# A change to a kernel

A Trainium2 kernel in raw Bass. Each change is traced through the code before it is run; then its result is given, and at the end why.

## The inputs

From the reference program:

~~~python
D_MODEL = 1024
BATCH = 1
SEQ = 1024
DEPTH = 2
N_A_LAYERS = (DEPTH + 1) // 2
N_B_LAYERS = DEPTH // 2
DEEPNORM_ALPHA = (2.0 * DEPTH) ** 0.25
DEEPNORM_BETA = (8.0 * DEPTH) ** -0.25
LN_EPS = 1e-5
RMS_EPS = 1e-5
GLA_HEADS = 4
GLA_DK_TOTAL = D_MODEL // 2
GLA_DV_TOTAL = D_MODEL
GLA_DK = GLA_DK_TOTAL // GLA_HEADS
GLA_DV = GLA_DV_TOTAL // GLA_HEADS
GLA_GATE_RANK = 16
GLA_GATE_TAU = 16.0
GLA_CHUNK = 64
GLA_IN = 2 * GLA_DK_TOTAL + 2 * GLA_DV_TOTAL + GLA_GATE_RANK
SWA_GROUPS = ((128, 1), (512, 4), (2048, 16))
SWA_N_GROUPS = len(SWA_GROUPS)
SWA_HEAD_DIM = 128
SWA_Q_HEADS = 8
SWA_KV_HEADS = 2
SWA_REP = SWA_Q_HEADS // SWA_KV_HEADS
SWA_OUT = SWA_Q_HEADS * SWA_HEAD_DIM
SWA_Q_TOTAL = SWA_N_GROUPS * SWA_OUT
SWA_IN = SWA_Q_TOTAL + SWA_OUT
SWA_KV_HALF = SWA_N_GROUPS * SWA_KV_HEADS * SWA_HEAD_DIM
SWA_KV_TOTAL = 2 * SWA_KV_HALF
SWA_BLOCK = 128
ROPE_THETA = 10000.0
N_MIXERS = 2
RMS_EPS_2 = 1e-6
Q_BLOCK = 128
MAX_POS_OFFSET = 4096
DA_HEADS = 8
def setup_inputs(seed=0):
    out = dict(first_inputs(seed))
    for name, value in second_inputs(seed + 1).items():
        if name != "x":
            out[name + "_2"] = value
    return out
def setup_inputs(seed=0):
    import zlib
    import numpy as np
    out = dict(_drawn_inputs(seed))
    spreads = {}
    factors = {'gla_w_a2': 2.706,
     'gla_b_a2': 6.492,
     'gla_norm_g': 8.0,
     'norm_g0_2': 6.451,
     'lam_q1_2': 7.681,
     'lam_k1_2': 5.957,
     'lam_q2_2': 5.891,
     'lam_k2_2': 8.0,
     'subln_g_2': 6.041,
     'ada_b1_2': 5.0,
     'norm_g1_2': 8.0,
     'q_a_norm_g_2': 8.0,
     'kv_a_norm_g_2': 8.0,
     'final_norm_g_2': 2.965}
    for name, (base, spread) in spreads.items():
        noise = np.random.default_rng([zlib.crc32(name.encode()), seed]).standard_normal(out[name].shape)
        drawn = base * np.exp(spread * noise) if base else spread * noise
        out[name] = __import__('jax').numpy.asarray(drawn.astype(out[name].dtype))
    for name, factor in factors.items():
        out[name] = (out[name] * factor).astype(out[name].dtype)
    return out
~~~

## The kernel

This version passes the check below. Parts that the changes do not touch are left out, as marked.

~~~python
import math
from collections import namedtuple
from contextlib import ExitStack
import numpy as np
import concourse.bass as bass
from concourse import mybir
F32 = mybir.dt.float32
F32R = mybir.dt.float32r
I32 = mybir.dt.int32
ALU = mybir.AluOpType
ACT = mybir.ActivationFunctionType
AX = mybir.AxisListType
P = 128
S = 1024
# ... lines 15 to 17 left out
HALF = 512
# ... lines 19 to 22 left out
GLA_HEADS, GLA_DK, GLA_DV, CHUNK, GLA_RANK, GLA_TAU = 4, 128, 256, 64, 16, 16.0
# ... lines 24 to 46 left out
        self.x_t, self.w_slots, self.vecs_in, self.ident_in, self.c_in, self.ada_t = (
            d[n] for n in ("x_t", "w_slots", "vecs_in", "ident_in", "c_in", "ada_t"))
# ... lines 49 to 53 left out
def semaphores(nc, prefix, names):
    return namedtuple("Semaphores", names)(*(nc.alloc_semaphore(prefix + n) for n in names))
def weight_stream(nc, g, block, name, per=2):
    lo, hi = FIRST[name] + 4, min(FIRST[name] + SLOTS[name] + 4, N_SLOTS)
    n_pairs = (hi - lo) // 2
    def loads(sp):
        if n_pairs <= 0:
            return
        with sp.Fori(0, n_pairs) as i:
            for u in range(2):
                sp.wait_ge(g.raw_free, i * 2 + (lo + u - 1))
                sp.dma_start(g.w_raw[:, u, :], g.w_slots[bass.ds(i * 2 + (lo + u), 1), :, :]
                             .rearrange("o p n -> (o p) n")).then_inc(g.raw_full[u], 16)
    return loads
def column_parts(n):
    return [slice(i * (S // n), (i + 1) * (S // n)) for i in range(n)]
def pool_product(nc, out, in0, in1, op):
    for c in column_parts(4):
        last = nc.gpsimd.tensor_tensor(out[:, c], in0[:, c], in1[:, c], op)
    return last
def pool_high(nc, out, raw):
    for c in column_parts(2):
        nc.gpsimd.tensor_scalar(out[:, c], raw[:, c], 1.0, 0.0, ALU.mult, ALU.add)
def split_slot(nc, pool, g, base, off):
    u = base % 2
    pool.wait_ge(g.raw_full[u], off * 8 + 16 * (base // 2 + 1))
    pool.wait_ge(g.slot_done, off + (base - 1))
    pool.sem_inc(g.split_begun, 1)
    pool_high(nc, g.w_hi[:, u, :], g.w_raw[:, u, :])
    pool.drain()
    pool_product(nc, g.w_lo[:, u, :], g.w_raw[:, u, :], g.w_hi[:, u, :], ALU.subtract)\
        .then_inc(g.w_ready, 1)
    pool.drain()
    pool.sem_inc(g.raw_free, 1)
# ... lines 88 to 93 left out
def project_half(nc, g, dst, u, half, x_hi, x_lo, k_tiles=range(KT), first_block=0, signal=None, weights=None):
    n = len(k_tiles)
    both_hi, both_lo = weights or (g.w_hi, g.w_lo)
    for j, k in enumerate(k_tiles):
        w_hi = both_hi[:, u, (first_block + j) * P:(first_block + j + 1) * P]
        w_lo = both_lo[:, u, (first_block + j) * P:(first_block + j + 1) * P]
        cols = slice(half * HALF, (half + 1) * HALF)
        nc.tensor.matmul(dst, w_hi, x_hi[:, k, cols], start=(j == 0), stop=False)
        nc.tensor.matmul(dst, w_hi, x_lo[:, k, cols], start=False, stop=False)
        mm = nc.tensor.matmul(dst, w_lo, x_hi[:, k, cols], start=False, stop=(j == n - 1))
    if signal is not None:
        mm.then_inc(signal, 1)
    return mm
def keep_busy(nc, g, spare, n):
    for _ in range(n):
        nc.tensor.matmul(spare[:, 0:P], g.ones[:, :], g.ones[:, :], start=True, stop=True)
def vec(g, name, j=0):
    return g.vecs[:, VEC[name] + j:VEC[name] + j + 1]
def vec_at(g, name, j):
    return g.vecs[:, bass.ds(j + VEC[name], 1)]
def gate_phase(nc, g):
    s0 = FIRST["gate"]
# ... lines 116 to 131 stand in the diff
                sp.wait_ge(g.raw_free, u + 1)
                sp.dma_start(g.w_raw[:, u, :], g.w_slots[2 + u]).then_inc(g.raw_full[u], 16)
            sp.wait_ge(g.raw_free, s0 + 3)
            sp.dma_start(g.w_raw[:, 0, :], g.w_slots[s0 + 4]).then_inc(g.raw_full[0], 16)
            sp.wait_ge(m.const_in, 32)
# ... lines 137 to 156 stand in the diff
                w = slice(k * P, (k + 1) * P)
                for half in range(2):
                    dst, cols = g.pj[:, 0, half * HALF:(half + 1) * HALF], slice(half * HALF, (half + 1) * HALF)
                    nc.tensor.matmul(dst, g.w_hi[:, 0, w], g.x_hi[:, k, cols], start=(k == 0), stop=False)
                    nc.tensor.matmul(dst, g.w_hi[:, 0, w], g.x_lo[:, k, cols], start=False, stop=False)
                    mm = nc.tensor.matmul(dst, g.w_lo[:, 0, w], g.x_hi[:, k, cols], start=False, stop=(k == KT - 1))
# ... lines 163 to 188 stand in the diff
def gate_banks(g, h):
    return g.pj[:, h, :] if h < 2 else g.at[:, (h - 2) * S:(h - 1) * S]
def gla_phase(nc, g):
    s0 = FIRST["gla"]
    N_ROWS = 48
    with ExitStack() as ctx:
        sb = lambda n, shape, dt=F32: ctx.enter_context(nc.sbuf_tensor(n, shape, dt))
        q_t, k_t, v_t = sb("gla_q", [P, S]), sb("gla_k", [P, S]), sb("gla_v_t", [P, S])
        v = sb("gla_v", [P, NT, GLA_DV])
        dd = sb("decays", [P, 2, S])
        mm_in = sb("level_operand", [P, 2, S])
        tmp = sb("masked", [P, S])
        att = sb("gla_att", [P, S])
        qe, kd_t = sb("decayed_q", [P, S]), sb("decayed_k_t", [P, S])
        kd = sb("decayed_k", [P, NT, P])
        dec = sb("chunk_decay", [P, CHUNKS])
        st = sb("state", [P, 4, GLA_DV])
        ada_row, dots = sb("ada_row", [P, D]), sb("ada_dots", [P, N_ROWS])
        rows, silu, c_row = (g.o_t[:, 6, :], ada_row[:, :]), g.o_t[:, 7, :], g.o_t[:, 3, :]
        turns, whole, ang = g.o_t[:, 3, :], g.o_t[:, 4, :], g.o_t[:, 5, :]
        pos = whole.bitcast(I32)
        row_in = [nc.alloc_semaphore(f"gla_row{u}") for u in range(2)]
        softplus = [dd[:, 0, :], dd[:, 1, :], mm_in[:, 0, :], mm_in[:, 1, :]]
        reset, low = att, tmp
        names = ("tables z_abs soft_ready gate_free act_evac exps subs level_ready level_done att_acc vt_done v_ready kdt_ready kd_done kd_ready "
                 "qe_ready th_ready ds_done st_ready o_done o_evac sq_ready ms_done rs_ready head_end eb_ready kde_ready ms_read "
                 "c_in c_tanh silu_ready row_used pos_in ang_ready sin_ready cos_ready rope_ready rope_out o_hi_ready o_lo_ready").split()
        m = semaphores(nc, "gla_", names)
        block = ctx.enter_context(nc.Block())
        NL = len(LEVELS) + 1
        DIAGONAL = NL - 1
        at = g.at
        PLACES = (("A", "B", "C", "D", "E"), ("A", "B", "C", "D", "E", *range(1, 8)), ("A", "B", "C", "D", "E", *range(1, 8)), ("A", "B", "C", "D"))
        DOTS_AT, count = {}, 0
        for h, places in enumerate(PLACES):
            for place in places:
                n = 2 if place in ("A", "B", "D", "E") else 1
                DOTS_AT[h, place] = range(count, count + n)
# ... lines 227 to 229 left out
        def _(sp):
            sp.dma_start(reset[:, :], g.reset_in).then_inc(m.tables, 16)
            sp.dma_start(g.level_mask[:, :, :], g.level_mask_in.rearrange("l p n -> p l n")).then_inc(m.tables, 16)
            sp.dma_start(c_row, g.c_in.broadcast_to([P, D])).then_inc(m.c_in, 16)
            sp.dma_start(pos, g.pos_in.broadcast_to([P, S])).then_inc(m.pos_in, 16)
            sp.wait_ge(g.raw_free, s0 + 2)
            sp.dma_start(g.w_raw[:, 1, :], g.w_slots[s0 + 3]).then_inc(g.raw_full[1], 16)
            weight_stream(nc, g, block, "gla")(sp)
        @block.tensor
        def _(pe):
            def start_slot(h, j):
                pe.wait_ge(g.w_ready, h * 6 + (s0 + j + 1))
                if j < 2:
                    pe.wait_ge(m.gate_free, h * 2 + (j + 1))
                else:
                    pe.wait_ge(m.act_evac, h * 4 + (j - 1))
            def half(j, k):
                dst = g.pj[:, j % 2, k * HALF:(k + 1) * HALF]
                project_half(nc, g, dst, j % 2, k, g.x_hi, g.x_lo, signal=g.slot_done if k else None)
            def eighth(q):
                dst, cols = g.pj[:, 0, q // 4 * HALF:(q // 4 + 1) * HALF], slice(q // 4 * HALF, (q // 4 + 1) * HALF)
                for k in (2 * (q % 4), 2 * (q % 4) + 1):
                    w = slice(k * P, (k + 1) * P)
                    nc.tensor.matmul(dst, g.w_hi[:, 0, w], g.x_hi[:, k, cols], start=(k == 0), stop=False)
                    nc.tensor.matmul(dst, g.w_hi[:, 0, w], g.x_lo[:, k, cols], start=False, stop=False)
                    mm = nc.tensor.matmul(dst, g.w_lo[:, 0, w], g.x_hi[:, k, cols], start=False, stop=(k == KT - 1))
                if q == 7:
                    mm.then_inc(g.slot_done, 1)
            def out_products(k):
                if k == 0:
                    pe.wait_ge(g.w_ready, s0 + GLA_HEADS * 6 + 2)
                    pe.wait_ge(m.gate_free, GLA_HEADS * 2 + 2)
# ... lines 262 to 269 left out
            def head(h, last):
                def level(n):
                    if n == DIAGONAL:
                        pe.wait_ge(m.act_evac, h * 4 + 2)
                        pe.wait_ge(m.head_end, h + 1)
                    else:
                        pe.wait_ge(m.level_ready, h * (NL - 1) + (n + 1))
                        pe.wait_ge(m.att_acc, h * NL + (n + 1))
# ... lines 278 to 284 left out
                    mm.then_inc(m.level_done, 1)
# ... lines 286 to 296 left out
                pe.wait_ge(m.act_evac, h * 4 + 3)
# ... lines 298 to 303 left out
                pe.wait_ge(m.act_evac, h * 4 + 4)
                pe.wait_ge(m.v_ready, h * 2 + 1)
# ... lines 306 to 313 left out
                pe.wait_ge(m.v_ready, h * 2 + 2)
                pe.wait_ge(m.kdt_ready, h + 1)
                transposes(kd_t, m.kd_done)
                pe.wait_ge(m.kd_ready, h + 1)
                pe.wait_ge(m.qe_ready, h + 1)
                pe.wait_ge(m.att_acc, h * NL + NL)
                for p in range(NT):
                    for c in (2 * p, 2 * p + 1):
                        if c == CHUNKS - 1:
                            continue
                        if c >= 2:
                            pe.wait_ge(m.st_ready, h * (CHUNKS - 1) + (c - 1))
                        r = slice(CHUNK * (c % 2), CHUNK * (c % 2) + CHUNK)
# ... lines 327 to 330 left out
                    for j in range(2):
# ... lines 332 to 334 left out
                        for c in (2 * p, 2 * p + 1):
                            if c == 0:
                                continue
# ... lines 338 to 351 left out
                    out_products(0)
                pe.wait_ge(m.sq_ready, h + 1)
                pe.wait_ge(m.st_ready, h * (CHUNKS - 1) + (CHUNKS - 1))
                for k in range(2):
                    for j in range(2):
                        mm = nc.tensor.matmul(at[:, S + k * HALF:S + (k + 1) * HALF], g.ones[:, :],
                                              mm_in[:, j, k * HALF:(k + 1) * HALF], start=(j == 0), stop=(j == 1))
                mm.then_inc(m.ms_done, 1)
                if not last:
                    half(1, 1)
                else:
# ... lines 363 to 368 stand in the diff
            with pe.Fori(0, GLA_HEADS - 1) as h:
                head(h, False)
            head(GLA_HEADS - 1, True)
        @block.scalar
        def _(act):
            act.sem_inc(m.ms_read, 1)
            for h in range(GLA_HEADS):
                nc.scalar.activation(softplus[h], gate_banks(g, h), ACT.Abs, bias=vec(g, "b_a2", h)).then_inc(m.z_abs, 1)
            nc.scalar.preload_act_table_set(LN_EXP)
            act.drain()
            for h in range(GLA_HEADS):
                nc.scalar.activation(softplus[h], softplus[h], ACT.Exp, scale=-1.0)
            act.drain()
            for h in range(GLA_HEADS):
                nc.scalar.activation(softplus[h], softplus[h], ACT.Ln, bias=vec(g, "one")).then_inc(m.soft_ready, 1)
            act.wait_ge(m.c_in, 16)
            nc.scalar.activation(silu, c_row, ACT.Tanh, scale=0.5).then_inc(m.c_tanh, 1)
            def load_row(r):
                if r < N_ROWS:
                    if r >= 2:
                        act.wait_ge(m.row_used, r - 1)
                    nc.scalar.dma_start(rows[r % 2], g.ada_t[r]).then_inc(row_in[r % 2], 16)
            for r in range(2):
                load_row(r)
            for h in range(GLA_HEADS):
# ... lines 394 to 396 left out
                def level_exp(n):
                    act.wait_ge(m.subs, h * (NL - 1) + (n + 1))
                    nc.scalar.activation(dd[:, n % 2, :], dd[:, n % 2, :], ACT.Exp, scale=1.0 / GLA_TAU).then_inc(m.exps, 1)
                act.wait_ge(g.slot_done, h * 6 + (s0 + 1))
                nc.scalar.activation(q_t[:, :], g.pj[:, 0, :], ACT.Copy, scale=GLA_DK ** -0.5).then_inc(m.act_evac, 1)
                act.wait_ge(g.slot_done, h * 6 + (s0 + 2))
                nc.scalar.copy(k_t[:, :], g.pj[:, 1, :]).then_inc(m.act_evac, 1)
# ... lines 404 to 413 left out
                nc.scalar.copy(v_t[:, :], g.pj[:, 0, :]).then_inc(m.act_evac, 1)
# ... lines 415 to 418 left out
                for j in range(2):
                    act.wait_ge(m.vt_done, h * 2 + (j + 1))
                    nc.scalar.copy(v[:, :, j * P:(j + 1) * P], at[:, S:2 * S].rearrange("p (t d) -> p t d", d=P))\
                        .then_inc(m.v_ready, 1)
                    if j == 0:
                        act.wait_ge(g.slot_done, h * 6 + (s0 + 4))
                        nc.scalar.copy(v_t[:, :], g.pj[:, 1, :]).then_inc(m.act_evac, 1)
# ... lines 426 to 428 left out
                nc.scalar.activation(kd_t[:, :], kd_t[:, :], ACT.Exp, scale=1.0 / GLA_TAU).then_inc(m.exps, 1)
# ... lines 430 to 439 left out
                act.wait_ge(m.kd_done, h + 1)
                nc.scalar.copy(kd[:, :, :], at[:, S:2 * S].rearrange("p (t d) -> p t d", d=P)).then_inc(m.kd_ready, 1)
                for p in range(NT):
                    act.wait_ge(m.o_done, h * NT + (p + 1))
                    src = at[:, (p % 2) * HALF:(p % 2) * HALF + 2 * P].rearrange("p (j s) -> p j s", s=P)
                    nc.scalar.copy(dd[:, :, p * P:(p + 1) * P], src).then_inc(m.o_evac, 1)
                    rows_behind(p)
                    if h == GLA_HEADS - 1 and p < GLA_EARLY:
                        act.wait_ge(m.head_end, GLA_HEADS)
                        nc.scalar.activation(g.x_hi[:, p, :], g.o_t[:, p, :], ACT.Copy, scale=0.5).then_inc(m.o_hi_ready, 1)
# ... lines 450 to 452 left out
                    elif h == 1 and p == 4:
                        nc.scalar.activation(ang, ang, ACT.Abs)
                        act.drain()
                        nc.scalar.activation(ang, ang, ACT.Sin, scale=-1.0, bias=vec(g, "half_pi")).then_inc(m.cos_ready, 1)
# ... lines 457 to 460 left out
                act.wait_ge(m.att_acc, h * NL + NL)
                nc.scalar.activation(tmp[:, :], at[:, S:2 * S], ACT.Ln, scale=1.0 / GLA_DV, bias=vec(g, "eps1")).then_inc(m.ms_read, 1)
# ... lines 463 to 465 left out
        def _(pool):
            split_slot(nc, pool, g, s0 + 1, 0)
            with pool.Fori(0, GLA_HEADS) as h:
                def level_operand(n):
                    w = LEVELS[n]
                    pool.wait_ge(m.exps, h * NL + (n + 1))
                    if n >= 2:
                        pool.wait_ge(m.level_done, h * NL + n)
# ... lines 474 to 476 left out
                    for r in (slice(0, half), slice(half, 2 * half)):
                        nc.gpsimd.tensor_tensor(o_[:, r, w // 2:], d_[:, r, w // 2:], q_[:, r, w // 2:], ALU.mult)
                    for r in (slice(0, half), slice(half, 2 * half)):
                        last = nc.gpsimd.tensor_tensor(o_[:, r, :w // 2], d_[:, r, :w // 2], k_[:, r, :w // 2], ALU.mult)
                    last.then_inc(m.level_ready, 1)
# ... lines 482 to 484 left out
                pool.wait_ge(m.act_evac, h * 4 + 2)
# ... lines 486 to 488 left out
                pool.wait_ge(m.eb_ready, h + 1)
                pool_product(nc, qe[:, :], qe[:, :], q_t[:, :], ALU.mult).then_inc(m.qe_ready, 1)
                for n in range(3, 5):
                    level_operand(n)
                split_slot(nc, pool, g, base + 3, h * 6)
                level_operand(5)
                pool.wait_ge(m.exps, h * NL + NL)
                pool_product(nc, kd_t[:, :], kd_t[:, :], k_t[:, :], ALU.mult).then_inc(m.kdt_ready, 1)
                split_slot(nc, pool, g, base + 4, h * 6)
                split_slot(nc, pool, g, base + 5, h * 6)
# ... lines 499 to 505 stand in the diff
            dve.drain()
            dve.wait_ge(m.tables, 32)
            for h in range(GLA_HEADS):
                dve.wait_ge(m.soft_ready, h + 1)
                nc.vector.tensor_tensor(low[:, :], g.b[:, h, :], softplus[h], ALU.subtract)
                dve.drain()
                nc.vector.tensor_tensor_scan(g.b[:, h, :], reset[:, :], low[:, :], 0.0, ALU.mult, ALU.add)
                dve.drain()
            dve.wait_ge(m.c_tanh, 1)
            nc.vector.scalar_tensor_tensor(out=silu, in0=silu, scalar=1.0, in1=c_row, op0=ALU.add, op1=ALU.mult).then_inc(m.silu_ready, 1)
            dve.drain()
            dve.sem_inc(m.head_end, 1)
            def angles(step):
                if step == 0:
# ... lines 520 to 522 left out
                    nc.vector.tensor_scalar(ang, ang, vec(g, "inv"), None, ALU.mult)
                elif step == 1:
                    nc.vector.tensor_scalar(turns, ang, 1.0 / (2 * math.pi), None, ALU.mult)
                    dve.drain()
                    nc.vector.tensor_scalar(whole, turns, ROUND, None, ALU.add)
                elif step == 2:
                    nc.vector.tensor_scalar(whole, whole, ROUND, None, ALU.subtract)
                    dve.drain()
                    nc.vector.scalar_tensor_tensor(out=ang, in0=whole, scalar=-TWO_PI[0], in1=ang, op0=ALU.mult, op1=ALU.add)
                elif step == 3:
                    nc.vector.scalar_tensor_tensor(out=ang, in0=whole, scalar=-TWO_PI[1], in1=ang, op0=ALU.mult, op1=ALU.add)
                    dve.drain()
                    nc.vector.scalar_tensor_tensor(out=ang, in0=whole, scalar=-TWO_PI[2], in1=ang, op0=ALU.mult, op1=ALU.add)
                elif step == 4:
                    nc.vector.tensor_scalar(whole, ang, -1.0, -math.pi, ALU.mult, ALU.add)
                    nc.vector.tensor_scalar(turns, ang, -1.0, math.pi, ALU.mult, ALU.add)
# ... lines 539 to 542 left out
            for h in range(GLA_HEADS):
                b = g.b[:, bass.ds(h, 1), :]
                def dots_here(place):
                    for r in dots_at(h, place):
                        dve.wait_ge(row_in[r % 2], 16 * (r // 2 + 1))
                        nc.vector.tensor_tensor_reduce(rows[r % 2], rows[r % 2], silu, 0.5, 0.0, ALU.mult, ALU.add, dots[:, r:r + 1])\
                            .then_inc(m.row_used, 1)
                def sub(n):
                    w = LEVELS[n]
                    if n >= 2:
                        dve.wait_ge(m.level_ready, h * (NL - 1) + (n - 1))
# ... lines 554 to 557 left out
                    nc.vector.tensor_tensor(d_[:, :, :w // 2], ref, view[:, :, :w // 2], ALU.subtract).then_inc(m.subs, 1)
                def acc(n):
                    dve.wait_ge(m.level_done, h * NL + (1 if n == DIAGONAL else n + 2))
                    tiled = lambda a: a.rearrange("p (t s) -> p t s", s=P)
                    if n == DIAGONAL:
                        mask = g.level_mask[:, n:n + 1, :].broadcast_to([P, NT, P])
                        nc.vector.tensor_tensor(tiled(att[:, :]), tiled(at[:, 0:S]), mask, ALU.mult).then_inc(m.att_acc, 1)
                    else:
                        mask = g.level_mask[:, n:n + 1, :].bitcast(I32).broadcast_to([P, NT, P])
                        nc.vector.copy_predicated(tiled(att[:, :]), mask, tiled(at[:, 0:S])).then_inc(m.att_acc, 1)
                    dve.drain()
                def gate(j):
                    dve.wait_ge(m.th_ready, h * 2 + (j + 1))
                    o = g.o_t[:, bass.ds(h * 2 + j, 1), :].rearrange("p o s -> p (o s)")
                    nc.vector.scalar_tensor_tensor(out=o, in0=o, scalar=1.0, in1=g.pj[:, j, :], op0=ALU.add, op1=ALU.mult)\
                        .then_inc(m.gate_free, 1)
# ... lines 574 to 576 left out
                if h == 2:
                    dve.wait_ge(m.cos_ready, 1)
                    nc.vector.tensor_scalar(whole, whole, vec(g, "sign"), None, ALU.mult).then_inc(m.rope_ready, 1)
# ... lines 580 to 586 left out
                nc.vector.tensor_tensor(kd_t[:, :].rearrange("p (n w) -> p n w", w=CHUNK),
                                        last[:, :, CHUNK - 1:CHUNK].broadcast_to([P, CHUNKS, CHUNK]), last,
                                        ALU.subtract).then_inc(m.kde_ready, 1)
# ... lines 590 to 595 left out
                for c in range(CHUNKS - 1):
# ... lines 597 to 607 left out
                    else:
                        nc.vector.scalar_tensor_tensor(out=st[:, (c + 1) % 4, :], in0=st[:, c % 4, :], scalar=dec[:, c:c + 1],
                                                       in1=src, op0=ALU.mult, op1=ALU.add).then_inc(m.st_ready, 1)
                    dve.drain()
                if h == GLA_HEADS - 1:
                    for k in range(GLA_EARLY):
                        dve.wait_ge(m.o_hi_ready, k + 1)
                        nc.vector.scalar_tensor_tensor(out=g.x_lo[:, k, :], in0=g.o_t[:, k, :], scalar=0.5, in1=g.x_hi[:, k, :],
                                                       op0=ALU.mult, op1=ALU.subtract).then_inc(m.o_lo_ready, 1)
# ... lines 617 to 625 left out
                dve.sem_inc(m.head_end, 1)
# ... lines 627 to 641 left out
def out_phase(nc, g, idx):
    s0 = FIRST[f"out{idx}"]
    center, rms, final = idx < 2, idx > 0, idx == 3
    both = center and rms
# ... lines 646 to 649 left out
    with ExitStack() as ctx:
        sb = lambda n, shape, dt=F32: ctx.enter_context(nc.sbuf_tensor(f"out{idx}_" + n, shape, dt))
        n_own = 1 if final else KT - 2
        own_hi, own_lo = sb("w_hi", [P, n_own, S], F32R), sb("w_lo", [P, n_own, S], F32R)
# ... lines 654 to 664 left out
        m = semaphores(nc, f"out{idx}_", names)
        res_in = [nc.alloc_semaphore(f"out{idx}_res{i}") for i in range(8)]
# ... lines 667 to 670 left out
        bank = lambda b: at[:, b * HALF:(b + 1) * HALF]
# ... lines 672 to 686 left out
        def _(sp):
            def load_residual(half):
                for i in range(4):
                    if 2 * i + 1 >= to_split:
                        sp.wait_ge(m.split, split_of(half, 2 * i + 1))
                    sp.dma_start(t[:, 2 * i:2 * i + 2, cols[half]], residual[2 * i:2 * i + 2, :, cols[half]].rearrange("k p s -> p k s"))\
                        .then_inc(res_in[half * 4 + i], 16)
            def load_weights(lo, hi):
                for slot in range(lo, min(hi, N_SLOTS)):
                    sp.wait_ge(g.raw_free, slot - 1)
                    sp.dma_start(g.w_raw[:, slot % 2, :], g.w_slots[slot]).then_inc(g.raw_full[slot % 2], 16)
# ... lines 698 to 702 left out
            if idx == 0:
                for dst, src in ((g.swa_cos, g.swa_cos_in), (g.swa_sin, g.swa_sin_in), (g.swa_band, g.swa_band_in)):
                    sp.dma_start(dst[:, :], src).then_inc(m.tables, 16)
                for b in range(2):
                    sp.dma_start(tmp[b::2, 0, 0:P], g.swa_blocks_in[b * P // 2:(b + 1) * P // 2, :]).then_inc(m.tables, 16)
            elif idx == 1:
                for dst, n in ((g.cos, 0), (g.sin, 1)):
                    sp.dma_start(dst[:, :], g.rope_d[n]).then_inc(m.tables, 16)
# ... lines 711 to 721 left out
            if center:
                sp.wait_ge(m.tables, 80 if idx == 0 else 32)
        @block.gpsimd
        def _(pool):
            def split(slot, hi, lo):
                u = slot % 2
                pool.wait_ge(g.raw_full[u], 16 * (slot // 2 + 1))
                pool.sem_inc(g.split_begun, 1)
                pool_high(nc, hi, g.w_raw[:, u, :])
                pool.drain()
                pool_product(nc, lo, g.w_raw[:, u, :], hi, ALU.subtract).then_inc(g.w_ready, 1)
                pool.drain()
                pool.sem_inc(g.raw_free, 1)
# ... lines 735 to 750 left out
        def _(pe):
# ... lines 752 to 757 left out
            def unit(half, slot):
                n = half * KT + slot
                if half == 0:
                    pe.wait_ge(g.w_ready, s0 + slot + 1)
                if LAST_IN_BANK[n] is not None:
                    pe.wait_ge(m.evac, LAST_IN_BANK[n] + 1)
                for k in range(first if (half, slot) in begun else 0, KT):
                    if n == 0 and k in IDLE:
                        keep_busy(nc, g, bank(0), IDLE[k])
                    if slot == 0 and k >= to_split:
                        pe.wait_ge(m.split, split_of(half, k))
# ... lines 769 to 779 left out
            def next_slot(half, ks, us=(0,)):
                for k in ks:
                    pe.wait_ge(m.lo2_ready, half * KT + k + 1)
                    for u in us:
                        if k == 0:
                            if half == 0:
                                pe.wait_ge(g.w_ready, s0 + KT + 1 + u)
# ... lines 787 to 826 left out
        def _(act):
# ... lines 828 to 847 left out
            def pass_one(half, k):
                n, x = half * KT + k, t[:, k, cols[half]]
                act.wait_ge(m.scaled, n + 1)
                nc.scalar.activation(x, x, ACT.Identity, bias=vec(g, f"ln_b{idx}", k)).then_inc(m.x_ready, 1)
# ... lines 852 to 856 left out
                else:
                    nc.scalar.copy(g.x_hi[:, k, cols[half]], x).then_inc(m.hi2_ready, 1)
# ... lines 859 to 891 left out
        def _(dve):
            for half in range(2):
                for k in range(to_split, KT):
                    dve.wait_ge(m.hi_ready, split_of(half, k))
                    nc.vector.scalar_tensor_tensor(out=g.x_lo[:, k, cols[half]], in0=t[:, k, cols[half]], scalar=0.5,
                                                   in1=g.x_hi[:, k, cols[half]], op0=ALU.mult, op1=ALU.subtract).then_inc(m.split, 1)
            def evacuate(n):
# ... lines 899 to 914 left out
                else:
# ... lines 916 to 918 left out
                    if not final:
                        dve.drain()
                        dve.sem_inc(m.x_ready, 1)
            def add_square(n):
                half, k = divmod(n, KT)
                if k >= 1:
# ... lines 925 to 927 left out
                    nc.vector.tensor_tensor(a, sq[:, 0, :] if k == 1 else a, sq[:, n % 2, :], ALU.add).then_inc(m.sq_used, 2 if k == 1 else 1)
                    if k == KT - 1:
                        dve.drain()
                        dve.sem_inc(m.sums_ready, 1)
            def add_square2(k):
                if k >= 1:
# ... lines 934 to 936 left out
                    nc.vector.tensor_tensor(a, sq2[:, 0, :] if k == 1 else a, sq2[:, k % 2, :], ALU.add).then_inc(m.sq2_used, 2 if k == 1 else 1)
                    if k == KT - 1:
                        dve.drain()
                        dve.sem_inc(m.acc3_ready, 1)
# ... lines 941 to 950 left out
            def low(half, k):
                dve.wait_ge(m.hi2_ready, half * KT + k + 1)
                if rms:
                    shift = (idx - 1) * N_ROWS + k
                    nc.vector.scalar_tensor_tensor(out=g.x_lo[:, k, cols[half]], in0=tmp[:, k % 2, :], scalar=g.mod[:, shift:shift + 1],
                                                   in1=g.x_hi[:, k, cols[half]], op0=ALU.add, op1=ALU.subtract).then_inc(m.lo2_ready, 1)
# ... lines 957 to 999 left out
            for n in range(UNITS):
# ... lines 1001 to 1005 left out
                if idx == 0 and n == 8:
                    dve.wait_ge(m.tables, 80)
# ... lines 1008 to 1039 left out
def swa_phase(nc, g):
# ... lines 1041 to 1049 left out
    with ExitStack() as ctx:
# ... lines 1051 to 1064 left out
        m = semaphores(nc, "swa_", names)
        block = ctx.enter_context(nc.Block())
        bank = lambda b: g.at[:, b * HALF:(b + 1) * HALF]
# ... lines 1068 to 1098 left out
        def _(sp):
            def load(slot, u):
                sp.wait_ge(g.raw_free, slot + (s0 + 4 - 1))
                sp.dma_start(g.w_raw[:, u, :], g.w_slots[bass.ds(slot + (s0 + 4), 1), :, :].rearrange("o p n -> (o p) n"))\
                    .then_inc(g.raw_full[u], 16)
# ... lines 1104 to 1134 left out
        def _(pool):
            def rope(kind, j, nz):
# ... lines 1137 to 1142 left out
                for i in range(4):
                    part = lambda v: v[:, i * d // 4:(i + 1) * d // 4, :] if d > 1 else v[:, :, i * S // 4:(i + 1) * S // 4]
# ... lines 1145 to 1168 left out
        def _(pe):
            def piece(slot, u, e, *free, dst=proj, weights=None):
                half, q = divmod(e, 4)
                w_hi, w_lo = weights or (g.w_hi[:, u, :], g.w_lo[:, u, :])
                if q == 0:
                    if half == 0:
                        pe.wait_ge(g.w_ready, slot + (s0 + 1))
# ... lines 1176 to 1184 left out
            def value_tiles(kv, j, nz):
                pe.wait_ge(m.j_act, nz * 2 + 2)
                if kv > 0 or j > 0:
                    pe.wait_ge(m.v_ready, kv * (2 * G) + 2 * j)
# ... lines 1189 to 1191 left out
                mm.then_inc(m.vt_done, 1)
            def alone(kv):
                pending = None
                before = "k"
                if kv == 0:
                    pe.sem_inc(m.half_done, 2)
# ... lines 1198 to 1215 left out
            def head(kv, hh, h, nxt):
# ... lines 1217 to 1247 left out
                def weighted(i):
# ... lines 1249 to 1251 left out
                    if i == 0:
                        pe.wait_ge(m.o_taken, h + 1)
                        pe.wait_ge(m.v_ready, kv * (2 * G) + 2 * G)
# ... lines 1255 to 1265 left out
                def out_products(k):
                    if k == 0:
                        pe.wait_ge(g.w_ready, s0 + SLOTS["swa"] + 2)
# ... lines 1269 to 1308 left out
        def _(act):
            act.sem_inc(m.pt_evac, 2)
# ... lines 1311 to 1323 left out
            def take_values(kv, j):
                act.wait_ge(m.vt_done, kv * G + (j + 1))
                for b in range(2):
                    nc.scalar.copy(vals[:, j, 4 * b:4 * b + 4, :].rearrange("p t d -> p (t d)"), turn(b)).then_inc(m.v_ready, 1)
            def alone(kv):
                pending = None
                for kind, j, slot, nz in standalone(kv):
                    for half in range(2):
                        if half == 0 and kind == "v" and j < 2:
                            act.wait_ge(m.rope_ready, kv * ROPES + (2 + j))
                        elif half == 0 and kind == "q" and j < 2:
                            act.wait_ge(m.vt_done, kv * G + (2 + j))
# ... lines 1336 to 1343 left out
            def head(kv, hh, h, nxt):
# ... lines 1345 to 1355 left out
                def gate(half):
# ... lines 1357 to 1360 left out
                    nc.scalar.activation(g.o_t[:, bass.ds(h, 1), cols[half]], proj(half), ACT.Tanh, scale=0.5).then_inc(m.th_ready, 1)
# ... lines 1362 to 1366 left out
                def out_high(lo, hi):
                    for k in range(lo, hi):
                        act.wait_ge(m.o_taken, k + 2)
                        nc.scalar.activation(g.x_hi[:, k, :], g.o_t[:, k, :], ACT.Copy, scale=0.5).then_inc(m.o_hi_ready, 1)
                def take_p(i):
# ... lines 1372 to 1374 left out
                    nc.scalar.copy(pt[:, i % 2, 0:w, :], turn(i % 2)[:, 0:w * P].rearrange("p (a b) -> p a b", b=P)).then_inc(m.pt_evac, 1)
# ... lines 1376 to 1384 left out
                nc.scalar.copy(lse_t[:, :], turn(0)[0:96, 0:P]).then_inc(m.lt_ready, 1)
# ... lines 1386 to 1408 left out
        def _(dve):
# ... lines 1410 to 1412 left out
            dve.sem_inc(m.sm_done, 2)
            dve.sem_inc(m.o_taken, 1)
            dve.sem_inc(m.pv_done, 2)
# ... lines 1416 to 1431 left out
            def head(kv, hh, h, nxt):
# ... lines 1433 to 1438 left out
                def shift(i):
# ... lines 1440 to 1449 left out
                    nc.vector.tensor_tensor(tiled(pb[:, i, :]), tiled(bank(i % 2)), mask, ALU.add).then_inc(m.sm_done, 1)
# ... lines 1451 to 1458 left out
                def out_low(lo, hi):
                    for k in range(lo, hi):
                        dve.wait_ge(m.o_hi_ready, k + 1)
                        nc.vector.scalar_tensor_tensor(out=g.x_lo[:, k, :], in0=g.o_t[:, k, :], scalar=0.5, in1=g.x_hi[:, k, :],
                                                       op0=ALU.mult, op1=ALU.subtract).then_inc(m.o_lo_ready, 1)
# ... lines 1464 to 1474 left out
                nc.vector.tensor_tensor(spread(lse[:, :]), spread(lse[:, :]), dense(nm[:, :]), ALU.subtract).then_inc(m.lse_ready, 1)
# ... lines 1476 to 1494 left out
                nc.vector.tensor_tensor(ee[:, 0, :], ee[:, 0, :], ee[:, 2, :], ALU.add).then_inc(m.z_ready, 1)
# ... lines 1496 to 1504 left out
                nc.vector.tensor_tensor(spread(lse[:, :]), spread(turn(1)[:, 0:96]), dense(nm[:, :]), ALU.add).then_inc(m.f_ready, 1)
# ... lines 1506 to 1521 left out
def da_phase(nc, g):
# ... lines 1523 to 1525 left out
    with ExitStack() as ctx:
# ... lines 1527 to 1540 left out
        m = semaphores(nc, "da_", names)
        block = ctx.enter_context(nc.Block())
        bank = lambda c, half: g.at[:, c * S + half * HALF:c * S + (half + 1) * HALF]
# ... lines 1544 to 1600 left out
        def _(pe):
# ... lines 1602 to 1704 left out
            def first_piece(l, half):
                w_hi, w_lo = g.da_weights[l]
# ... lines 1707 to 2095 left out
def mla_phase(nc, g):
# ... lines 2097 to 2100 left out
    with ExitStack() as ctx:
# ... lines 2102 to 2160 left out
        def _(pe):
# ... lines 2162 to 2187 left out
            def head(h, last):
# ... lines 2189 to 2213 left out
                def out_products(half, slot, rows):
# ... lines 2215 to 2217 left out
                    w_hi, w_lo = last_weights(g, slot)
# ... lines 2219 to 2396 left out
def build(nc, d, stop=None):
    g = Program(d)
    ctx = ExitStack()
    with ctx:
# ... lines 2401 to 2403 left out
        g.w_hi, g.w_lo = sb("w_hi", [P, 2, S], F32R), sb("w_lo", [P, 2, S], F32R)
        g.w_raw = sb("w_raw", [P, 2, S])
        g.o_t = sb("o_t", [P, KT, S])
        g.vecs, g.ident, g.ones = sb("vecs", [P, N_VECS]), sb("ident", [P, P]), sb("ones", [P, P])
        g.mod = sb("modulation", [P, 48])
        g.pj = ctx.enter_context(nc.psum_tensor("pj", [P, 2, S], F32))
        g.at = ctx.enter_context(nc.psum_tensor("at", [P, 2 * S], F32))
        g.raw_full = [sem("raw_full0"), sem("raw_full1")]
        g.raw_free, g.split_begun, g.w_ready, g.slot_done = (sem(n) for n in ("raw_free", "split_begun", "w_ready", "slot_done"))
# ... lines 2413 to 2513 left out
    half = P // 2
# ... lines 2515 to 2569 left out
~~~

## The check

Each version is built for the chip and then run in the instruction-level simulator with its race detector on. The run must end, and the outputs must be finite and agree with the reference within bounds. A version can fail by a data race, a semaphore race, a deadlock, NaN or inf, wrong values, a read of memory that it has not written, or a refusal by the build. The simulator fills memory that was never written with NaN and refuses most reads of bytes that still belong to an earlier tile.

## Change 1, to the kernel above

~~~diff
--- before.py
+++ after.py
@@ -116,16 +116,17 @@
     with ExitStack() as ctx:
         a_hi = ctx.enter_context(nc.sbuf_tensor("a_hi", [P, 1, S], F32R))
         a_lo = ctx.enter_context(nc.sbuf_tensor("a_lo", [P, 1, S], F32R))
-        x_in = [nc.alloc_semaphore(f"x_in{i}") for i in range(4)]
-        m = semaphores(nc, "gate_", "const_in ones_ready x_hi_ready x_lo_ready a_hi_ready a_lo_ready".split())
+        x_in = [nc.alloc_semaphore(f"x_in{i}") for i in range(5)]
+        x_parts = (slice(0, 1), slice(1, 2), slice(2, 4), slice(4, 6), slice(6, 8))
+        m = semaphores(nc, "gate_", "const_in ones_ready w_hi_ready x_hi_ready x_lo_ready a_hi_ready a_lo_ready".split())
         block = ctx.enter_context(nc.Block())
         @block.sync
         def _(sp):
-            for i in range(4):
-                sp.dma_start(g.o_t[:, 2 * i:2 * i + 2, :], g.x_t[2 * i:2 * i + 2].rearrange("k p s -> p k s"))\
-                    .then_inc(x_in[i], 16)
-                if i < 2:
-                    sp.dma_start(g.w_raw[:, i, :], g.w_slots[i]).then_inc(g.raw_full[i], 16)
+            sp.dma_start(g.w_raw[:, 0, :], g.w_slots[0]).then_inc(g.raw_full[0], 16)
+            for i, part in enumerate(x_parts):
+                sp.dma_start(g.o_t[:, part, :], g.x_t[part].rearrange("k p s -> p k s")).then_inc(x_in[i], 16)
+                if i == 2:
+                    sp.dma_start(g.w_raw[:, 1, :], g.w_slots[1]).then_inc(g.raw_full[1], 16)
             sp.dma_start(g.vecs[:, :], g.vecs_in).then_inc(m.const_in, 16)
             sp.dma_start(g.ident[:, :], g.ident_in).then_inc(m.const_in, 16)
             for u in range(2):
@@ -137,20 +138,20 @@
         @block.gpsimd
         def _(pool):
             nc.gpsimd.memset(g.ones[:, :], 1.0).then_inc(m.ones_ready, 1)
-            for u in range(2):
-                pool.wait_ge(g.raw_full[u], 16)
-                pool.sem_inc(g.split_begun, 1)
-                pool_high(nc, g.w_hi[:, u, :], g.w_raw[:, u, :])
-                pool.drain()
-                pool_product(nc, g.w_lo[:, u, :], g.w_raw[:, u, :], g.w_hi[:, u, :], ALU.subtract)\
-                    .then_inc(g.w_ready, 1)
-                pool.drain()
-                pool.sem_inc(g.raw_free, 1)
+            pool.wait_ge(g.raw_free, 1)
+            pool.sem_inc(g.split_begun, 1)
+            pool.wait_ge(g.raw_full[1], 16)
+            pool.sem_inc(g.split_begun, 1)
+            pool_high(nc, g.w_hi[:, 1, :], g.w_raw[:, 1, :])
+            pool.drain()
+            pool_product(nc, g.w_lo[:, 1, :], g.w_raw[:, 1, :], g.w_hi[:, 1, :], ALU.subtract).then_inc(g.w_ready, 1)
+            pool.drain()
+            pool.sem_inc(g.raw_free, 1)
             split_slot(nc, pool, g, s0 + 2, 0)
         @block.tensor
         def _(pe):
             pe.wait_ge(m.ones_ready, 1)
-            keep_busy(nc, g, g.pj[:, 0, :], 40)
+            keep_busy(nc, g, g.pj[:, 0, :], 26)
             pe.wait_ge(g.w_ready, s0 + 1)
             for k in range(KT):
                 pe.wait_ge(m.x_lo_ready, k + 1)
@@ -163,26 +164,34 @@
             mm.then_inc(g.slot_done, 1)
             pe.wait_ge(g.w_ready, s0 + 2)
             keep_busy(nc, g, g.at, 9)
-            pe.wait_ge(m.a_lo_ready, 1)
-            for h in range(GLA_HEADS):
-                for half in range(2):
+            for half in range(2):
+                pe.wait_ge(m.a_lo_ready, half + 1)
+                for h in range(GLA_HEADS):
                     cols = slice(half * HALF, (half + 1) * HALF)
                     mm = project_half(nc, g, gate_banks(g, h)[:, cols], 1, half, a_hi, a_lo, range(1), first_block=h)
             mm.then_inc(g.slot_done, 1)
         @block.scalar
         def _(act):
+            act.wait_ge(g.raw_full[0], 16)
+            nc.scalar.copy(g.w_hi[:, 0, :], g.w_raw[:, 0, :]).then_inc(m.w_hi_ready, 1)
             for k in range(KT):
-                act.wait_ge(x_in[k // 2], 16)
+                act.wait_ge(x_in[k if k < 2 else k // 2 + 1], 16)
                 nc.scalar.copy(g.x_hi[:, k, :], g.o_t[:, k, :]).then_inc(m.x_hi_ready, 1)
             act.wait_ge(g.slot_done, s0 + 1)
-            nc.scalar.copy(a_hi[:, 0, :], g.pj[:, 0, :]).then_inc(m.a_hi_ready, 1)
+            for c in column_parts(2):
+                nc.scalar.copy(a_hi[:, 0, c], g.pj[:, 0, c]).then_inc(m.a_hi_ready, 1)
         @block.vector
         def _(dve):
+            dve.wait_ge(m.w_hi_ready, 1)
+            nc.vector.tensor_tensor(g.w_lo[:, 0, :], g.w_raw[:, 0, :], g.w_hi[:, 0, :], ALU.subtract).then_inc(g.w_ready, 1)
+            dve.drain()
+            dve.sem_inc(g.raw_free, 1)
             for k in range(KT):
                 dve.wait_ge(m.x_hi_ready, k + 1)
                 nc.vector.tensor_tensor(g.x_lo[:, k, :], g.o_t[:, k, :], g.x_hi[:, k, :], ALU.subtract).then_inc(m.x_lo_ready, 1)
-            dve.wait_ge(m.a_hi_ready, 1)
-            nc.vector.tensor_tensor(a_lo[:, 0, :], g.pj[:, 0, :], a_hi[:, 0, :], ALU.subtract).then_inc(m.a_lo_ready, 1)
+            for i, c in enumerate(column_parts(2)):
+                dve.wait_ge(m.a_hi_ready, i + 1)
+                nc.vector.tensor_tensor(a_lo[:, 0, c], g.pj[:, 0, c], a_hi[:, 0, c], ALU.subtract).then_inc(m.a_lo_ready, 1)
 TWO_PI = (6.28125, 0.0019350051879882812, 2 * math.pi - 6.28125 - 0.0019350051879882812)
 ROUND = 1.5 * 2.0 ** 23
 LN_EXP = "natural_log_exp_and_others"
@@ -363,6 +372,7 @@
                     for k in range(1, GLA_EARLY):
                         out_products(k)
             for j in range(2):
+                pe.wait_ge(m.z_abs, j + 1)
                 start_slot(0, j)
                 half(j, 0)
                 half(j, 1)
@@ -499,7 +509,6 @@
         @block.vector
         def _(dve):
             for h in range(GLA_HEADS):
-                dve.wait_ge(m.z_abs, h + 1)
                 z = nc.vector.tensor_scalar(g.b[:, h, :], gate_banks(g, h), vec(g, "b_a2", h), 0.0, ALU.add, ALU.min)
                 if h < 2:
                     z.then_inc(m.gate_free, 1)
~~~

### Trace

1. The diff in order.
 - Gate setup: `x_in` has five semaphores, `x_parts` five slices, `w_hi_ready` is new.
 - Gate sync: slot 0 loads first, then x tiles 0, 1, 2-3, then slot 1, then 4-5, 6-7.
 - Gate pool: the slot 0 split goes, and slot 1 is split behind `raw_free` 1.
 - Gate tensor: 26 warm-up matmuls instead of 40, and the gate product has `half` outermost behind `a_lo_ready` 1 and 2.
 - Gate scalar and vector: they split slot 0 into `w_hi[:,0]`, `w_lo[:,0]`, and `a_hi`/`a_lo` go in two column parts.
 - GLA tensor: `pe.wait_ge(m.z_abs, j + 1)` before `start_slot(0, j)`.
 - GLA vector: `dve.wait_ge(m.z_abs, h + 1)` is removed before the read of `gate_banks(g, h)`.

2. Input indices. `k if k < 2 else k // 2 + 1` gives 0, 1, 2, 2, 3, 3, 4, 4 for k = 0..7, while the slices hold tiles 0; 1; 2-3; 4-5; 6-7. Each copy of `o_t[:, k, :]` waits for its own load. Each semaphore receives one increment of 16. The vector engine reads `o_t` after `x_hi_ready`, hence after the load as well. A one-element slice keeps three dimensions, so the rearrange is legal.

3. Slot 0. Scalar waits `raw_full[0]` 16, writes `w_hi[:,0]` in F32R, and signals `w_hi_ready`. Vector waits for it, writes `w_lo[:,0]`, signals `w_ready` 1, drains, and raises `raw_free` to 1. These operands are SBUF, with the same dtypes as the `x_hi`/`x_lo` pair. Could the slot 2 load overwrite `w_raw[:,0]` too early? Sync waits `raw_free` 1, which follows vector's read, which follows scalar's. The reuse is ordered.

4. Semaphores with two incrementers. `raw_free` and `w_ready` now rise from vector and from pool. Pool starts with `pool.wait_ge(g.raw_free, 1)`, after vector's `w_ready` increment and drain. So `w_ready` goes 1 then 2, and `raw_free` 1 then 2. Tensor's wait for `w_ready` `s0 + 1` = 1 can be met only by vector. `split_begun` still rises only on pool, and pool executes both increments in order; the count of two is kept.

5. Slot 2. `split_slot` with base 2 waits `raw_full[0]` 16 * 2 = 32 and `slot_done` 1, then writes `w_hi[:,0]`. Tensor has finished slot 0 by then, and tensor itself waited for vector's `w_ready`, so vector's read of `w_hi[:,0]` is past as well. Slot 3 goes into `w_raw[:,1]` after `raw_free` 2, which pool raises after its drain. No wait cycle exists: slot 0, slot 1 and all x loads are issued before sync waits on `raw_free`.

6. Gate product and banks. `pj[:,0,:]` is two banks, 0 and 1, of 512 fp32 values. Scalar copies columns 0-511 and raises `a_hi_ready` to 1; then it copies 512-1023 while vector reads 0-511. Do the two engines meet in a bank? They are in banks 1 and 0, so not there. Vector reads the second part only after `a_hi_ready` 2.

7. Tensor then writes `gate_banks(0)[:, 0:512]`, bank 0, after `a_lo_ready` 1: both readers of bank 0 are done while vector may still be in bank 1. Heads 1, 2, 3 at half 0 go to `pj[:,1]` and `at`, which nobody reads. Half 1 of head 0 writes bank 1 after `a_lo_ready` 2. Each (head, half) owns a whole bank with one start, so the changed nesting clears no open group. The operands `a_hi`, `a_lo` at columns 0-511 are written before count 1. `slot_done` rises once, to 2.

8. Warm-up. The first `keep_busy` writes `pj[:,0,0:128]` before the real group, whose k = 0 has start. Tensor order makes 26 or 40 equally safe.

9. GLA tensor. `gate_free` used to imply scalar's read as well, because vector waited for `z_abs`. Now tensor waits `z_abs` j + 1 itself. For j = 0 it holds both `z_abs` 1 and `gate_free` 1, for j = 1 both counts 2, before overwriting `pj`. The banks of heads 2 and 3 lie in `at`. The first level product waits `m.head_end` 1, which vector raises after `soft_ready` 4, which follows all four Abs reads. Overwrites are covered.

10. GLA vector. Scalar's stream opens with `sem_inc`, then `nc.scalar.activation(softplus[h], gate_banks(g, h), ACT.Abs, ...)` for h = 0..3 with no wait. Vector's stream opens with `tensor_scalar(g.b[:, h, :], gate_banks(g, h), ...)`, now also without a wait. At h = 0 both read `pj[:,0,:]`, banks 0 and 1, on all 128 partitions. Does any line keep them apart? `z_abs` is no longer waited by vector; the `soft_ready` and `tables` waits come after its four reads; `gate_free` goes to tensor alone. Nothing orders h = 0, nor h = 1, 2, 3.

11. Is it harmless because both only read? The bytes do not change, and their outputs `g.b` and `dd`/`mm_in` are separate. But the Trainium skill's page on PSUM says that two different engines in one bank and 32-partition quadrant at once collide, ScalarE read with VectorE read included, and that colliding readers mostly get wrong data. Both engines start the block at about the same time on the same banks, each taking about a microsecond over 1024 columns, so the overlap is near certain. The other printed scalar and vector reads of shared banks are ordered, such as vector's `gate(j)` behind `th_ready` and `a_lo` behind `a_hi_ready`.

12. Weighing. The gate-phase rewrite closes everywhere, and tensor's overwrites are guarded. What remains is the unordered pair of reads in the same PSUM banks at the opening of the GLA phase. It is met on every likely schedule, and counts as a bank conflict if the detector treats two reads as the chip does; if the detector ignores read pairs, the version would pass. The forecast is a bank conflict, with real doubt on that point.

Verdict before the run: it fails with a data race (chance of passing: 45 in 100).

### Result

The version failed with a data race.

~~~text
PsumBankConflict: PSUM bank conflict (core 0): Activation READ(pj) and the earlier DVE READ(pj) both use PSUM bank 0, partitions 0-31, and nothing orders them: the earlier instruction is DVE instruction #12 and engine Activation is only synchronized with DVE instructions through #11.
Prior Instruction I-2063 : DVE TensorScalarPtr out=[dt.float32@gate_cumsum_set:[[4096, 128], [1, 1024]]] in=[dt.float32@pj_set:[[2048, 128], [1, 1024]], dt.float32@vecs_set:[[128, 128], [1, 1]], 0] op0=AluOpType.add reverse0=False op1=AluOpType.min reverse1=False apply_transpose=False is_tensor_scalar_addr=False is_scalar_tensor_tensor=False is_tensor_tensor_scan=False negate_second_output=False  update:S[gla_gate_free]++1
Current Instruction I-1516 : ACT Activation out=[dt.float32@decays_set:[[2048, 128], [1, 1024]]] in=[dt.float32@pj_set:[[2048, 128], [1, 1024]], dt.float32@vecs_set:[[128, 128], [1, 1]], 1, 0] func=ActivationFunctionType.Abs  update:S[gla_z_abs]++1
~~~

## Trying a fix

Step 10 found this: the current I-1516 is scalar's `Abs` read, the prior I-2063 vector's `tensor_scalar` read; both use `pj` bank 0. The `z_abs` wait removed from vector must return, for every `h`, before each read.

~~~diff
--- before.py
+++ after.py
@@ -510,4 +510,5 @@
         def _(dve):
             for h in range(GLA_HEADS):
+                dve.wait_ge(m.z_abs, h + 1)
                 z = nc.vector.tensor_scalar(g.b[:, h, :], gate_banks(g, h), vec(g, "b_a2", h), 0.0, ALU.add, ALU.min)
                 if h < 2:
~~~

Vector now reads the banks of head `h` only after scalar's `Abs` on them has completed; scalar's later `Abs` reads use other banks. Scalar waits for nothing from vector before these reads, so no cycle arises, and the counts 1 to 4 are reached. Tensor keeps its own `z_abs` wait, which is consistent with this one. The rewritten gate phase already ran ahead of this point; what remains is a later fault behind left-out lines. Chance of passing: 93 in 100.

The patched version passed the check.

The run shows that the restored wait is enough for the check, which found no second fault; the patched version was not run on a chip. The patch cures the fault, since each of the four reads by vector follows scalar's read of the same head. It gives up the change's removal of this wait, and with it any overlap of the two reads of one head, even in different banks. Tensor's `pe.wait_ge(m.z_abs, j + 1)` is now implied by `gate_free`.

## Why change 1 failed

The deciding rule is in the Trainium skill's PSUM page and in the message: two engines in one bank and quadrant conflict even when both only read. Before the change, `dve.wait_ge(m.z_abs, h + 1)` kept vector's read behind scalar's; tensor's new wait orders only tensor's overwrite.

A chip would be harmed if the reads overlap: the page reports `PSUM_COLLISION` (status 1004) and mostly wrong data for colliding readers. The failing version was not run on a chip.

The trace in hindsight. The trace reached the real cause; steps 10 and 11 decided it and hold. The result settles the doubt left in step 12: the detector does count a pair of reads. The message names head 0, the first pair in step 10; heads 1 to 3 lacked the same order, as the code shows, though the message does not reach them. The gate-phase findings of steps 2 to 8 agree with the patched version, which leaves those lines alone and passes. The near certain overlap in step 11 is an estimate, not run.

To carry over. When a wait between two reads of PSUM by different engines is removed, check that something else orders them in every bank and 32-partition quadrant they share, since a read against a read conflicts there. A wait moved to the engine that later overwrites does not order the two readers.
